# A change to a kernel

A Trainium2 kernel in Tile. Each change is traced through the code before it is run; then its result is given, and at the end why.

## The inputs

From the reference program:

~~~python
D_MODEL = 1024
BATCH = 1
SEQ = 256
DEPTH = 2
HEAD_DIM = 64
HEADS_PER_GROUP = 8
DILATION_GROUPS = ((128, 1), (512, 4), (2048, 16))
N_GROUPS = len(DILATION_GROUPS)
N_ATTN_HEADS = N_GROUPS * HEADS_PER_GROUP
QKV_WIDTH = N_ATTN_HEADS * HEAD_DIM
ATTN_OUT = HEADS_PER_GROUP * HEAD_DIM
CONV_WIDTH = D_MODEL
CONV_K = 3
D_FF = ((8 * D_MODEL // 3) + 127) // 128 * 128
IN_WIDTH = 3 * QKV_WIDTH + 3 * CONV_WIDTH + 2 * D_MODEL
NUM_BUCKETS = 32
MAX_DISTANCE = 2048
BLOCK = 128
N_SUB = 3
EPS = 1e-6
NEG_INF = -1e30
MLSTM_INNER = 2 * D_MODEL
MLSTM_HEADS = 4
MLSTM_HEAD_DIM = MLSTM_INNER // MLSTM_HEADS
MLSTM_CONV = 4
QKV_BLOCK = 4
MLSTM_CHUNK = 128
S5_GROUP = 16
S5_GROUPS = D_MODEL // S5_GROUP
S5_STATE = 64
S5_CHUNK = 128
DT_MIN = 0.001
DT_MAX = 0.1
D_FF_2 = 2816
N_EXPERTS = 8
TOP_K = 2
N_EVEN = (DEPTH + 1) // 2
N_ODD = DEPTH // 2
DEEPNORM_ALPHA = (2 * DEPTH) ** 0.25
DEEPNORM_BETA = (8 * DEPTH) ** -0.25
LN_EPS = 1e-5
_drawn_inputs = setup_inputs
def setup_inputs(seed=0):
    out = dict(first_inputs(seed))
    for name, value in second_inputs(seed + 1).items():
        if name != "x":
            out[name + "_2"] = value
    return out
def setup_inputs(seed=0):
    import zlib
    import numpy as np
    out = dict(_drawn_inputs(seed))
    spreads = {}
    factors = {'ada_b_2': 3.736,
     'ln_mix_g_2': 3.49,
     'ln_mix_b_2': 3.45,
     'ln_ffn_g_2': 3.708,
     'ln_ffn_b_2': 3.578,
     'mlstm_conv_b_2': 8.0,
     'mlstm_norm_w_2': 8.0,
     'mlstm_skip_2': 8.0,
     's5_lambda_re_2': 64.0,
     's5_lambda_im_2': 64.0,
     's5_b_re_2': 64.0,
     's5_b_im_2': 62.944,
     's5_c_re_2': 41.848,
     's5_c_im_2': 59.536,
     's5_log_dt_2': 60.096,
     's5_b_glu_2': 8.0}
    for name, (base, spread) in spreads.items():
        noise = np.random.default_rng([zlib.crc32(name.encode()), seed]).standard_normal(out[name].shape)
        drawn = base * np.exp(spread * noise) if base else spread * noise
        out[name] = __import__('jax').numpy.asarray(drawn.astype(out[name].dtype))
    for name, factor in factors.items():
        out[name] = (out[name] * factor).astype(out[name].dtype)
    return out
~~~

## The kernel

This version passes the check below. Parts that the changes do not touch are left out, as marked.

~~~python
import math
from contextlib import ExitStack
import numpy as np
import concourse.bass as bass
import concourse.tile as tile
from concourse import mybir
from concourse._compat import with_exitstack
import concourse._compat as _compat
def _quiet(msg, *args, **kwargs):
    pass
_compat.warn_once_per_call_stack = _quiet
_compat.log.warn_once_per_call_stack = _quiet
F32 = mybir.dt.float32
F32R = mybir.dt.float32r
I32 = mybir.dt.int32
AF = mybir.ActivationFunctionType
OP = mybir.AluOpType
AX = mybir.AxisListType
P = 128
D = 1024
T = 256
NT = 2
KD = D // P
FF = 2816
KF = FF // P
NEG = -1e30
ALPHA = 4.0 ** 0.25
RAW = 3
RING = 6
LAG = 1
EDGE = 5
TR = 5
LEAD = 4
# ... lines 34 to 50 stand in the diff
class Load:
    def __init__(self, src, kt, w):
        self.src, self.kt, self.w, self.raw, self.index = src, kt, w, None, None
        self.early = False
class Part:
    def __init__(self, load, k0, kt, job, kind="mm"):
        self.load, self.k0, self.kt, self.job, self.kind = load, k0, kt, job, kind
        self.hi = self.lo = None
def weave(main, extra, first=0, last=4):
    n, m = len(main), len(extra)
    out, j = [], 0
    span = n - first - last
    for i, b in enumerate(main):
        if b.k0 == 0:
            while j < m and i >= first + (j + 1) * span / (m + 1):
                out.append(extra[j])
                j += 1
        out.append(b)
    return out + extra[j:]
class Kern:
    def __init__(self, ctx, tc, a, out):
        self.tc, self.nc, self.a, self.out = tc, tc.nc, a, out
        self.n = 0
        self.tc = tc
        sb = lambda name, bufs=1: ctx.enter_context(tc.tile_pool(name=name, bufs=bufs))
        self.pc = sb("consts")
        self.pt = sb("temps")
        self.pp = ctx.enter_context(tc.tile_pool(name="psum", bufs=8, space=bass.MemoryType.PSUM))
        self.pd = ctx.enter_context(tc.tile_pool(name="dram", bufs=1, space=bass.MemoryType.DRAM))
        ctx.enter_context(tc.manual_schedule())
        self.ctx = ctx
        self.pw_ctx = None
        self.arena(16)
        self.weights(RAW, RING)
        self.stream, self.loads, self.dma_ptr, self.conv_ptr = [], [], 0, 0
        self.lead, self.oldest, self.stop = LEAD, 0, None
        self.starting = True
        self.later, self.acc_next = [], []
        self.jobs = 0
        self.bg = []
        self.bg_rate = 0.0
        self.bg_acc = 0.0
        self.pending = None
        self.st, self.half_done = {}, set()
    def weights(self, raw, ring):
        if self.pw_ctx:
            self.pw_ctx.close()
        self.pw_ctx = ExitStack()
        self.pw = self.pw_ctx.enter_context(self.tc.tile_pool(name=self.nm("wts"), bufs=1))
        self.raws, self.ring = raw, ring
    def psum(self, shape, name="ps"):
        return self.pp.tile(shape, F32, tag="ps", name=self.nm(name))
    def nm(self, s):
        self.n += 1
        return f"{s}_{self.n}"
    def arena(self, n):
        self.pa = self.ctx.enter_context(self.tc.tile_pool(name="arena", bufs=n))
        self.pa_n = n
    def ar(self, shape, dt=F32, name="ar"):
        return self.pa.tile(shape, dt, tag="ar", name=self.nm(name), bufs=self.pa_n)
    def t2(self, shape, dt=F32, name="t2"):
        return self.pt.tile(shape, dt, tag="t2", name=self.nm(name), bufs=8)
    def k1(self, shape, dt=F32, name="k1"):
        return self.pt.tile(shape, dt, tag="k1", name=self.nm(name), bufs=4)
    def b3(self, name):
        return self.pt.tile([P, 768], F32, tag="b3", name=self.nm(name), bufs=4)
    def sm(self, shape, name="sm", dt=F32):
        return self.pt.tile(shape, dt, tag="sm", name=self.nm(name), bufs=16)
    def add(self, parts):
        for b in parts:
            b.index = len(self.stream)
            self.stream.append(b)
            if b.load.index is None:
                b.load.index = len(self.loads)
                self.loads.append(b.load)
    def dma(self):
        b = self.loads[self.dma_ptr]
        self.dma_ptr += 1
        if b.raw is None:
            self.load(b)
    def load(self, b):
        if b.early:
            n = b.kt // 2
            b.raw = [self.ar([P, 1024], F32, "raw") for _ in range(2)]
            for h, r in enumerate(b.raw):
                self.nc.sync.dma_start(r.rearrange("p (k n) -> p k n", k=n), b.src[:, h * n:h * n + n])
            return
        b.raw = self.pw.tile([P, 2048], F32, tag="raw", name=self.nm("raw"), bufs=self.raws)
# ... lines 139 to 147 stand in the diff
        nc = self.nc
        b = self.stream[self.conv_ptr]
        self.conv_ptr += 1
        while self.dma_ptr < min(self.window(b.load.index), self.stop or len(self.loads)):
            self.dma()
        if b.kind == "mm":
            w, n = b.load.w, b.kt * b.load.w
            raw = b.load.raw[b.k0 > 0] if b.load.early else b.load.raw[:, b.k0 * w:b.k0 * w + n]
            hi = self.pw.tile([P, 1024], F32R, tag="hi", name=self.nm("hi"), bufs=self.ring)
            lo = self.pw.tile([P, 1024], F32R, tag="lo", name=self.nm("lo"), bufs=self.ring)
            nc.scalar.copy(hi[:, :n], raw)
            nc.vector.tensor_tensor(lo[:, :n], raw, hi[:, :n].bitcast(F32), op=OP.subtract)
            b.hi = hi[:, :n].rearrange("p (k n) -> p k n", k=b.kt)
            b.lo = lo[:, :n].rearrange("p (k n) -> p k n", k=b.kt)
        elif b.kind == "use":
            b.job(b.load.view[:, b.k0:b.k0 + b.kt])
    def fetch(self, load):
        while self.dma_ptr <= load.index:
            self.dma()
        return load.view
    def ahead(self, part):
        self.conv_ptr = part.index + 1
        while self.dma_ptr < min(self.window(part.load.index + 1), self.stop or len(self.loads)):
            self.dma()
    def ensure(self, b):
        k, lead = b.index, self.lead
        room = self.ring - sum(p.kind == "mm" for p in self.stream[self.oldest:k + 1])
        lead = min(lead, room)
        while k + 1 < len(self.stream) and self.stream[k + 1].kind != "raw" and lead:
            if self.stop and self.stream[k + 1].load.index >= self.stop:
                break
            k += 1
            lead -= self.stream[k].kind == "mm"
        while self.conv_ptr <= k:
            self.conv()
    def defer(self, fn, n=2):
        self.later.append((self.jobs + n, fn))
    def go(self, gen, n=2):
        def step():
            for wait in gen:
                self.defer(step, wait)
                return
        self.defer(step, n)
    def until(self, ready):
        while not ready():
            x = min(self.later, key=lambda x: x[0])
            self.later.remove(x)
            x[1]()
    def acc_defer(self, fn, n):
        def now():
            if now in self.acc_next:
                self.acc_next.remove(now)
            if not done:
                done.append(1)
                fn()
        done = []
        self.acc_next.append(now)
        self.defer(now, n)
    def tick(self):
        self.jobs += 1
        due = [x for x in self.later if x[0] <= self.jobs]
        self.later = [x for x in self.later if x[0] > self.jobs]
        for _, fn in due:
            fn()
        self.bg_acc += self.bg_rate
        while self.bg_acc >= 1 and self.bg:
# ... lines 214 to 231 left out
    def bg_drain(self):
        while self.bg:
            self.bg_step()
    def flush(self):
        while self.later:
# ... lines 237 to 239 left out
    def job(self, b, t):
        self.ensure(b)
        b.job(t, b.hi, b.lo)
        self.tick()
    def phase(self, blocks, post, trans=None):
        n = len(blocks)
        a = b = 0
        while b < n:
# ... lines 248 to 273 left out
    def split_ps(self, hi, lo, ps):
        self.nc.scalar.copy(hi, ps)
        self.nc.vector.tensor_tensor(lo, ps, hi.bitcast(F32), op=OP.subtract)
    def wide_blocks(self, w, K, cols, x, done):
        parts = []
        for c0, cw, key in cols:
            kt = 2048 // cw
            ps = {}
            def job(t, hi, lo, k0, n, cw=cw, key=key, ps=ps):
# ... lines 283 to 285 left out
                for k in range(n):
                    kk = k0 + k
                    self.mm3(ps[t][:, :cw], xh(kk), xl(kk), hi[:, k], lo[:, k], kk == 0, kk == K - 1)
                if k0 + n == K:
                    done(t, key, ps[t][:, :cw])
            for k0 in range(0, K, kt):
                load = Load(w[k0 * P:(k0 + kt) * P, c0:c0 + cw].rearrange("(k p) n -> p k n", p=P), kt, cw)
                for h in range(2):
                    n = kt // 2
                    parts.append(Part(load, h * n, n, lambda t, hi, lo, k=k0 + h * n, n=n, job=job: job(t, hi, lo, k, n)))
        return parts
    def deep_blocks(self, w, K, x, ps, done=None):
        parts = []
        def job(t, hi, lo, kk):
# ... lines 300 to 302 left out
            for h in range(2):
                s = slice(h * 512, (h + 1) * 512)
                self.mm3(ps[t][h], xh(kk), xl(kk), hi[:, 0, s], lo[:, 0, s], kk == 0, kk == K - 1)
            if kk == K - 1 and done:
                done(t)
        for k0 in range(0, K, 2):
            load = Load(w[k0 * P:(k0 + 2) * P, :].rearrange("(k p) n -> p k n", p=P), 2, D)
            for h in range(2):
                parts.append(Part(load, h, 1, lambda t, hi, lo, k=k0 + h: job(t, hi, lo, k)))
# ... lines 312 to 350 left out
    def ada(self, w, cs, c0, fin):
        box = {}
        parts = []
        for k0 in range(0, KD, 2):
            def job(raw, k0=k0):
                nc = self.nc
                for k in range(2):
                    s = cs[:, k0 + k:k0 + k + 1]
                    if k0 + k == 0:
                        while self.acc_next and not self.starting:
                            self.acc_next.pop(0)()
                        if self.starting:
                            box[0] = self.ar([P, D], F32, "acc")
                        else:
                            box[0] = self.pt.tile([P, D], F32, tag="acc", name=self.nm("acc"), bufs=1)
                        nc.vector.tensor_scalar(box[0], raw[:, 0], s, None, op0=OP.mult)
                    else:
                        nc.vector.scalar_tensor_tensor(box[0], raw[:, k], s, box[0], op0=OP.mult, op1=OP.add)
                if k0 + 2 == KD:
                    self.acc_defer(lambda: fin(box[0]), 4)
            load = Load(w[k0 * P:(k0 + 2) * P, c0:c0 + D].rearrange("(k p) n -> p k n", p=P), 2, D)
            parts.append(Part(load, 0, 2, job, "use"))
        return parts
    def col_sum(self, acc):
        if self.starting:
            s = self.psum([P, KD])
            for f in range(KD):
                self.nc.tensor.matmul(s[:, f:f + 1], acc[:, f * P:(f + 1) * P], self.ones[:, :1], start=True, stop=True)
            return s
        s = self.pt.tile([P, KD], F32, tag="m8", name=self.nm("m8"), bufs=4)
        for k0 in (0, 4):
            self.nc.vector.tensor_reduce(s[:, k0:k0 + 4], self.transposed(acc[:, k0 * P:], 4), axis=AX.X, op=OP.add)
        return s
    def ada_scalars(self, key, w, cs, c0, bias, g=None, plus=False):
        def fin(acc):
            nc = self.nc
            t = bias
            nc.vector.tensor_tensor(t, self.col_sum(acc), bias, op=OP.add)
            if plus and g is not None:
# ... lines 390 to 392 left out
            self.mods[key] = t
        return self.ada(w, cs, c0, fin)
    def ada_gate(self, key, w, cs, c0, bias, scale, plus):
        def fin(acc):
            nc = self.nc
            d = [self.t2([P, 4, P]) for _ in range(2)]
            for f in range(KD):
                nc.vector.scalar_tensor_tensor(d[f // 4][:, f % 4], self.ident, bias[:, f:f + 1],
                                               acc[:, f * P:(f + 1) * P], op0=OP.mult, op1=OP.add)
            t = self.pt.tile([P, D], F32, tag="gate", name=self.nm("gate"), bufs=1)
            def spread():
                for h in range(2):
                    s = slice(h * 512, (h + 1) * 512)
# ... lines 406 to 408 left out
            self.defer(spread, 6)
            self.mods[key] = t
        return self.ada(w, cs, c0, fin)
    def gate_rows(self, i, part, scale):
        nc = self.nc
        vec = self.mods["v2", i, part]
# ... lines 415 to 421 left out
        t = self.pt.tile([P, D], F32, tag="gate", name=self.nm("gate"), bufs=1)
        for h in range(2):
            nc.scalar.activation(t[:, h * 512:(h + 1) * 512], ps[h], AF.Copy, scale=scale, bias=scale)
        self.mods["g2", i, part] = t
    def ada_second(self, i, part, what):
# ... lines 427 to 432 left out
        if what == "gate":
            return self.ada_gate(("g2", i, part), w, cs, (c + 2) * D, b(c + 2), 1.0 if part else 0.5, 1.0)
# ... lines 435 to 440 left out
        def scale_fin(acc):
            nc = self.nc
            one = b(c + 1)
            nc.vector.tensor_tensor(one, self.col_sum(acc), one, op=OP.add)
            nc.vector.tensor_scalar(one, one, 1.0, None, op0=OP.add)
            nc.vector.tensor_tensor(g, one, g, op=OP.mult)
            self.mods["A2", i, part] = g
        def shift_fin(acc):
            nc = self.nc
            t = b(c)
            nc.vector.tensor_tensor(t, self.col_sum(acc), t, op=OP.add)
            if bb is not None:
                nc.vector.tensor_tensor(bb, b(c + 1), bb, op=OP.mult)
                nc.vector.tensor_tensor(t, t, bb, op=OP.add)
            self.mods["sh2", i, part] = t
        return self.ada(w, cs, (c + 1) * D, scale_fin) + self.ada(w, cs, c * D, shift_fin)
    def ada_first(self, l, s, what):
        a = self.a
        w, cs = a["ada_w"][l], self.cs[0]
        if what == "gate":
# ... lines 461 to 467 left out
    def rms(self, t, dst):
        nc = self.nc
        ss = self.sm([P, 4])
        for h in range(2):
            s = slice(h * 512, (h + 1) * 512)
# ... lines 473 to 481 left out
    def to_feature(self, src, K, dst, A=None, sh=None):
        nc = self.nc
        split = []
        for k0 in range(0, K, 4):
# ... lines 486 to 489 left out
            s = slice(k0, k0 + kn)
            if A is None:
# ... lines 492 to 511 left out
    def enter_first(self, l, s):
        xn = {}
        def prep(t):
            xn[t] = self.ar([P, D], F32, "xn")
            self.rms(t, xn[t])
        def trans(t):
            self.to_feature(xn[t], KD, self.new_xT(t), self.mods["A", l, s], self.mods["sh", l, s])
# ... lines 519 to 523 left out
    def enter_second(self, i, part, last=False):
        nc = self.nc
        xn, box = {}, {}
        a = self.a
        def prep(t):
# ... lines 529 to 534 left out
            xn[t] = self.ar([P, D], F32, "xn")
            if (i, part) == (0, 0):
                self.rms(t, xn[t])
            else:
                self.ln(t, xn[t])
        def trans(t):
            if not last:
                self.to_feature(xn[t], KD, self.new_xT(t), self.mods["A2", i, part], self.mods["sh2", i, part])
            if last:
                keep(t)
            else:
                self.defer(lambda: keep(t), 12 - 4 * t)
        def keep(t):
            nc.vector.tensor_tensor(self.x[t], xn[t], box["g"], op=OP.mult)
# ... lines 549 to 576 left out
    def residual2(self, t, ps, gate):
        nc = self.nc
        for h in range(2):
            s = slice(h * 512, (h + 1) * 512)
            y = self.t2([P, 512])
            nc.vector.tensor_tensor(y, ps[h], gate[:, s], op=OP.mult)
            nc.vector.scalar_tensor_tensor(self.x[t][:, s], self.x[t][:, s], ALPHA, y, op0=OP.mult, op1=OP.add)
    def residual(self, t, ps, gate):
        nc = self.nc
        for h in range(2):
            s = slice(h * 512, (h + 1) * 512)
            y = self.t2([P, 512])
            nc.vector.tensor_tensor(y, ps[h], gate[:, s], op=OP.mult)
# ... lines 590 to 595 left out
    def ffn(self, wg, wu, wd, slots=False, x=None):
# ... lines 597 to 601 left out
        box = {}
        ps = {}
        def done(t, key, p):
# ... lines 605 to 615 left out
            def tr():
# ... lines 617 to 620 left out
                hi, lo = (v[:, i:i + n, t * P:(t + 1) * P] for v in hT[k0 // per])
                self.split_ps(hi, lo, pt[:, :n])
            self.defer(tr, TR)
# ... lines 624 to 633 left out
    def bias_table(self):
# ... lines 635 to 648 left out
        self.defer(put, 12)
    def transposed(self, src, n, by=None):
        ps = self.psum([P, 4, P])
        for k in range(n):
            s = src[:, k * P:(k + 1) * P]
            if by is None:
# ... lines 655 to 663 left out
    def attention(self, qT, kT, vt, o):
# ... lines 665 to 667 left out
        def load(h):
            bias[h] = self.b3("bias").rearrange("p (g k) -> p g k", g=3)
            b = self.btab
            nc.gpsimd.dma_start(bias[h], bass.AP(tensor=b.tensor, offset=b.offset + h * 384,
                                                 ap=[[1, P], [8 * 384, 3], [1, T]]))
# ... lines 673 to 690 left out
        def turn(h, t):
# ... lines 692 to 694 left out
            for i0 in range(0, len(parts), 4):
                part = parts[i0:i0 + 4]
                ps = self.psum([P, 4, P])
                for i, (g, kb) in enumerate(part):
# ... lines 699 to 702 left out
        def mix(h, t):
            pT, m, parts = st.pop((h, t))
            ps = self.psum([P, 64])
            for i, (g, kb) in enumerate(parts):
# ... lines 707 to 709 left out
        load(0)
        n = len(units)
        for i in range(n + 2):
            if i < n:
                if units[i][1] == 0 and units[i][0] + 1 < 8:
                    load(units[i][0] + 1)
# ... lines 716 to 721 left out
    def mixer(self, l):
        nc, a = self.nc, self.a
        qT, kT, vt, uT, zT, oT, held = {}, {}, {}, {}, {}, {}, {}
        thc, tha = {}, {}
        o = [None]
        def done(t, key, ps):
            what, j = key
            tc = slice(t * P, (t + 1) * P)
            if what in "qk":
# ... lines 731 to 738 left out
                self.defer(tr, 2)
            elif what == "v":
# ... lines 741 to 743 left out
                if j == 2 and t == 1:
# ... lines 745 to 748 left out
                    self.defer(start, 1)
# ... lines 750 to 752 left out
            elif what == "ch":
# ... lines 754 to 760 left out
                self.defer(tr, 3)
# ... lines 762 to 788 left out
        q, k, v = (cols(1536 * i, c, 3) for i, c in enumerate("qkv"))
        cb, cc, ch, gc, ga = (cols(4608 + 1024 * i, c, 2) for i, c in enumerate(("cb", "cc", "ch", "gc", "ga")))
# ... lines 791 to 799 left out
        def conv_done(t):
            for h in range(2):
                s = slice(h * 512, (h + 1) * 512)
# ... lines 803 to 814 left out
        def post1(t):
            for h in range(2):
                s = slice(h * 512, (h + 1) * 512)
# ... lines 818 to 823 left out
    def mlstm(self):
        nc, a = self.nc, self.a
        DH = 512
        xmT, xcT, zT, oT, zdone, box, vv, qk = {}, {}, {}, {}, {}, {}, {}, {}
        pso = {}
        mul, add = OP.mult, OP.add
        def prepare():
# ... lines 831 to 833 left out
            G = c2[:, 512:].rearrange("p (i j g) -> p i j g", i=2, j=16)
# ... lines 835 to 909 left out
        def head(h):
            G, bd = box["G"], box.pop(("bd", h))
            if h == 0:
                box["gate"] = self.psum([P, 4, NT, 8])
            for t in range(NT):
                n = 0
                for f in range(4):
                    for i, src in enumerate((xcT, xmT)):
                        nc.tensor.matmul(box["gate"][:, h, t], src[h][:, f, t * P:(t + 1) * P],
# ... lines 919 to 923 left out
            for i, to in enumerate((q, k)):
# ... lines 925 to 946 left out
        def rows():
            gate = self.t2([P, NT, 8])
            nc.vector.tensor_reduce(gate, box["gate"].rearrange("p h t g -> p t g h"), axis=AX.X, op=add)
            for t in range(NT):
                nc.vector.tensor_tensor(gate[:, t], gate[:, t], box["b"], op=add)
            yield 1
            r4 = [t[:4, i * T:(i + 1) * T] for t in (self.b3("row"), self.b3("row")) for i in range(3)]
            for c in range(2):
                ps = self.psum([4, NT, P])
                for t in range(NT):
                    nc.tensor.transpose(ps[:, t], gate[:, t, c * 4:c * 4 + 4], self.ident)
# ... lines 958 to 983 left out
            for i, r in enumerate((C, e)):
# ... lines 985 to 991 left out
        def weigh(h):
            while zdone.get(h, 0) < NT or h // 2 not in qk:
# ... lines 994 to 1038 left out
            for t in range(NT):
                tc = slice(t * P, (t + 1) * P)
# ... lines 1041 to 1066 left out
    def s5_prepare(self):
        nc, a = self.nc, self.a
        mul, add, sub = OP.mult, OP.add, OP.subtract
        tt, ts, stt = nc.vector.tensor_tensor, nc.vector.tensor_scalar, nc.vector.scalar_tensor_tensor
# ... lines 1071 to 1089 left out
        for c in (6.28125, 0.0019350051879882812, 3.0199159819567e-07):
            stt(th, k, -c, th, op0=mul, op1=add)
# ... lines 1092 to 1141 left out
        def halves(dst, in0, in1, op):
            for g in range(2):
                p = slice(g * 64, (g + 1) * 64)
                tt(dst[p, :, g], in0[p], in1[p], op=op)
        for q in range(8):
            bl = slice(4 * q, 4 * q + 4)
# ... lines 1148 to 1172 left out
            for i, (x, y, op) in enumerate(((br, bi, sub), (bi, br, add))):
# ... lines 1174 to 1180 left out
            for i, (x, y, op) in enumerate(((Br, Bi, sub), (Bi, Br, add))):
# ... lines 1182 to 1193 left out
            for g in range(2):
                p = slice(g * 64, (g + 1) * 64)
                for i, x in enumerate((B[:, 0], B[:, 1], cr, ci)):
# ... lines 1197 to 1238 left out
    def s5_parts(self):
        a = self.a
        R = {}
        parts = []
        for q in range(4):
            parts.append(Part(Load(self.dC[:, 4 * q:4 * q + 4].rearrange("p b i n -> p b (i n)"), 4, 3 * P), 0, 4, None, "raw"))
        R["C"] = list(parts)
        self.s5R = R
        box = {}
        def done(t, key, ps):
            which, j = key
            s = slice(j * 512, (j + 1) * 512)
# ... lines 1251 to 1253 left out
            if which == 0:
                nc.vector.tensor_tensor(y, y, self.mods["g2", 1, 0][:, s], op=OP.mult)
# ... lines 1256 to 1259 left out
            nc.vector.scalar_tensor_tensor(x, x, ALPHA, v, op0=OP.mult, op1=OP.add)
# ... lines 1261 to 1268 left out
        for p in (mm[2], mm[6]):
            p.load.early = True
        order = [0, 1, 4, 5, 2, 6, 3, 7]
        return parts, [mm[i] for i in order] + mm[8:]
    def enter_s5(self):
        nc = self.nc
        E, box = {}, {}
        self.s5U = box
        def prep(t):
            if t == 0:
# ... lines 1279 to 1285 left out
                box["gate"] = self.gate_rows(1, 0, 0.5)
                next(box["gate"])
# ... lines 1288 to 1291 left out
            else:
                def blocks(src, b0, n, i):
                    v = self.pw.tile([P, n, src.shape[2], P], F32, tag="lo" if i % 2 else "hi", name=self.nm("s5"), bufs=self.ring)
# ... lines 1295 to 1299 left out
            for h in range(2):
                for i in range(2):
                    p = slice(64 * i, 64 * i + 64)
# ... lines 1303 to 1305 left out
        def trans(t):
            if t == 0:
                AB = self.pt.tile([P, 2, 4, KD], F32, tag="s5ab", name="s5ab", bufs=1)
                for i, v in enumerate((self.mods["A2", 1, 0], self.mods["sh2", 1, 0])):
# ... lines 1310 to 1315 left out
            else:
                for _ in box["gate"]:
                    pass
            o = slice(64 - 64 * t, 128 - 64 * t)
# ... lines 1320 to 1322 left out
    def s5(self):
        nc, a = self.nc, self.a
        mul, add = OP.mult, OP.add
# ... lines 1326 to 1342 left out
        halves = slice(0, 64), slice(64, P)
# ... lines 1344 to 1360 left out
        def states(n, v):
            h, s = n // 2, slice(8 * (n % 2), 8 * (n % 2) + 8)
# ... lines 1363 to 1381 left out
        def gelu(q):
            y, v = ys.pop(q), self.t2([P, 2, T])
            act(v, y.rearrange("p k i c -> p k (i c)"), AF.Gelu_apprx_tanh)
            for t in range(NT):
                hi, lo = (self.s5g[t][q // 2][:, i, 2 * q % 4:2 * q % 4 + 2] for i in range(2))
                vt = v[:, :, t * P:(t + 1) * P]
                nc.scalar.copy(hi, vt)
                tt(lo, vt, hi.bitcast(F32), op=OP.subtract)
        def outputs(n, js):
            h, w = n // 2, (U[n // 2], *X[n // 2])
            if n < 2:
                C = [self.fetch(part.load).rearrange("p b (i n) -> p b i n", i=3) for part in R["C"][2 * n:2 * n + 2]]
# ... lines 1394 to 1402 left out
            for b in range(4):
                for k in range(2):
                    for i in range(4):
                        mm(ys[n][32 * b:32 * b + 32, k, i], 4 * k + b, slice(32 * i, 32 * i + 32), i + k == 0, i + k == 4)
# ... lines 1407 to 1417 left out
        for n in range(4):
            outputs(n, (0,))
            states(n, v[n])
            if n == 2:
                rows = [self.rows(a[f"ln_ffn_{c}_2"][0]) for c in "gb"]
                for b in self.loads:
                    if b.early and b.index < (self.stop or len(self.loads)):
                        self.load(b)
# ... lines 1426 to 1434 left out
        self.defer(lambda: gelu(3), 5)
        for t in range(NT):
            self.defer(lambda t=t: keep(t), 6 + 2 * t)
    def moe_parts(self, state):
        a = self.a
        parts = []
        for e in range(8):
# ... lines 1442 to 1445 left out
            def job(t, hi, lo, run=last.job, e=e, ps=ps):
                run(t, hi, lo)
                self.moe_out(state, e, ps[0])
            last.job = job
            if e < 7:
                mid = mine[len(mine) // 2]
                def job(t, hi, lo, run=mid.job, e=e):
                    run(t, hi, lo)
# ... lines 1454 to 1461 left out
    def enter_moe(self):
        nc, a = self.nc, self.a
        box = self.moe_in = {"xn": {}}
        def prep(t):
# ... lines 1466 to 1472 left out
            box["xn"][t] = self.pt.tile([P, D], F32, tag="xT", name=self.nm("xn"), bufs=4)
            self.ln(t, box["xn"][t])
        def trans(t):
            A, sh = self.mods["A2", 1, 1], self.mods["sh2", 1, 1]
            ps = [self.transposed(box["xn"][t][:, k0 * P:], 4) for k0 in (0, 4)]
            us = []
            for h in range(2):
                u = self.t2([P, 4, P])
                for k in range(4):
                    kk = 4 * h + k
                    if h:
                        nc.scalar.activation(u[:, k], ps[h][:, k], AF.Identity, scale=A[:, kk:kk + 1], bias=sh[:, kk:kk + 1])
                    else:
                        nc.vector.tensor_scalar(u[:, k], ps[h][:, k], A[:, kk:kk + 1], sh[:, kk:kk + 1],
                                                op0=OP.mult, op1=OP.add)
                us.append(u)
            pr = self.psum([P, 8])
            for k in range(KD):
                nc.tensor.matmul(pr, us[k // 4][:, k % 4], box["wr"][:, k], start=k == 0, stop=k == KD - 1)
            nc.vector.tensor_copy(box["lg"][:, t], pr)
            hi, lo = (self.ar([P, D], F32R, "xs") for _ in range(2))
            nc.scalar.copy(hi, box["xn"][t])
            if t == 0:
                nc.vector.tensor_tensor(lo, box["xn"][t], hi.bitcast(F32), op=OP.subtract)
            box.setdefault("xs", []).append((hi, lo))
        return prep, trans
    def moe_route(self, state):
        nc, a = self.nc, self.a
        tt, ts, stt = nc.vector.tensor_tensor, nc.vector.tensor_scalar, nc.vector.scalar_tensor_tensor
        box = self.moe_in
        c1, iota, below, lg = (box[k] for k in ("c", "iota", "below", "lg"))
        xs = box["xs"]
        r = c1[:, 64:64 + 14 * NT * 8].rearrange("p (i t e) -> p i t e", i=14, t=NT)
        desc, eq, w, oh1, oh2, l2, G, hot, S, pr1 = (r[:, i] for i in range(10))
        m1, m2, mx, th = (r[:, 10 + i, 0, :NT] for i in range(4))
        wide = lambda v: v[:, :, None].to_broadcast([P, NT, 8])
        for t in range(NT):
            ts(desc[:, t], iota[:, :8], -1.0, 8.0, op0=OP.mult, op1=OP.add)
        for l, m, oh in ((lg, m1, oh1), (l2, m2, oh2)):
            nc.vector.tensor_reduce(m, l, axis=AX.X, op=OP.max)
            tt(eq, l, wide(m), op=OP.is_equal)
            tt(w, eq, desc, op=OP.mult)
            nc.vector.tensor_reduce(mx, w, axis=AX.X, op=OP.max)
            tt(oh, w, wide(mx), op=OP.is_equal)
            if l is lg:
                stt(l2, oh, NEG, lg, op0=OP.mult, op1=OP.add)
        tt(hot, oh1, oh2, op=OP.add)
        tt(xs[1][1], box["xn"][1], xs[1][0].bitcast(F32), op=OP.subtract)
        pk = self.psum([P, 3, 8])
        nc.tensor.matmul(pk[:, 0], below, hot[:, 0], start=True, stop=True)
        nc.tensor.matmul(pk[:, 1], self.ones, hot[:, 0], start=True, stop=False)
        nc.tensor.matmul(pk[:, 1], below, hot[:, 1], start=False, stop=True)
        for t in range(NT):
            nc.tensor.matmul(pk[:, 2], self.ones, hot[:, t], start=t == 0, stop=t == NT - 1)
        stt(S, pk[:, :2], 1.0, hot, op0=OP.add, op1=OP.mult)
        ts(S, S, 1.0, None, op0=OP.subtract)
        acc = [self.ar([P, D], F32, "acc") for _ in range(NT)]
        cnt = self.sm([P, 4], "cnt", I32)[:, :1]
        state.update(xs=xs, S=S, G=G, iota=iota, cnt=cnt, into=acc)
        def weights():
            nc.vector.tensor_reduce(cnt, pk[:, 2], axis=AX.X, op=OP.max)
            tt(th, m1, m2, op=OP.subtract)
            nc.scalar.activation(th, th, AF.Tanh, scale=0.5)
            ts(m1, th, 0.5, 0.5, op0=OP.mult, op1=OP.add)
            ts(m2, th, -0.5, 0.5, op0=OP.mult, op1=OP.add)
            tt(oh1, oh1, wide(m1), op=OP.mult)
            tt(oh2, oh2, wide(m2), op=OP.mult)
            tt(G, oh1, oh2, op=OP.add)
        def keep(t):
# ... lines 1542 to 1549 stand in the diff
    def moe_gather(self, state, e):
        nc = self.nc
        A, sh = self.mods["A2", 1, 1], self.mods["sh2", 1, 1]
        both = self.pt.tile([P, 2, NT, P], F32R, tag="b3", name=self.nm("both"), bufs=4)
        to, back = both[:, 0], both[:, 1]
        for t in range(NT):
            nc.vector.tensor_scalar(to[:, t], state["iota"], state["S"][:, t, e:e + 1], None, op0=OP.is_equal)
        yield
        x = [self.pt.tile([P, KD, P], F32R, tag="xT", name=self.nm("xe"), bufs=4) for _ in range(2)]
        for k0 in range(0, KD, 4):
            ps = self.psum([P, 4, P])
            for k in range(4):
                f = slice((k0 + k) * P, (k0 + k + 1) * P)
                n = 0
                for t in range(NT):
                    for v in state["xs"][t]:
                        nc.tensor.matmul(ps[:, k], v[:, f], to[:, t], start=n == 0, stop=n == 3)
                        n += 1
            u = self.t2([P, 4, P])
            for k in range(4):
                kk = k0 + k
                nc.scalar.activation(u[:, k], ps[:, k], AF.Identity, scale=A[:, kk:kk + 1], bias=sh[:, kk:kk + 1])
            s = slice(k0, k0 + 4)
            nc.scalar.copy(x[0][:, s], u)
            nc.vector.tensor_tensor(x[1][:, s], u, x[0][:, s].bitcast(F32), op=OP.subtract)
            yield
        ps = self.psum([P, NT, P])
        for t in range(NT):
            nc.tensor.transpose(ps[:, t], to[:, t].bitcast(F32), self.ident)
        nc.scalar.copy(back, ps)
        state["x", e] = x
        state["back", e] = back
    def moe_out(self, state, e, ps):
        nc = self.nc
        y = [self.ar([P, D], F32R, "ye") for _ in range(2)]
        back = state.pop(("back", e))
        into = state["into"]
        if into is self.x:
            u = [self.t2([P, 512]) for _ in range(2)]
            for h in range(2):
                nc.vector.tensor_tensor(u[h], ps[h], self.mods["g2", 1, 1][:, h * 512:(h + 1) * 512], op=OP.mult)
            ps = u
        for h in range(2):
            s = slice(h * 512, (h + 1) * 512)
            self.split_ps(y[0][:, s], y[1][:, s], ps[h])
        first = e == 0 and into is not self.x
        def scatter():
            for h in range(2):
                for t in range(NT):
                    s = slice(h * 512, (h + 1) * 512)
                    p = self.psum([P, 512])
                    nc.tensor.matmul(p, back[:, t], y[0][:, s], start=True, stop=False)
                    nc.tensor.matmul(p, back[:, t], y[1][:, s], start=False, stop=True)
                    g, acc = state["G"][:, t, e:e + 1], into[t][:, s]
                    if first:
# ... lines 1605 to 1620 stand in the diff
            if i == 0 and self.conv_ptr < parts[0].index + 3:
                for _ in range(3):
                    self.conv()
        for p in parts:
            self.oldest = p.index
            self.job(p, 0)
        self.flush()
    def leave(self):
        nc = self.nc
        g, b = (self.rows(self.a[f"ln_ffn_{c}_2"][1], q) for c, q in (("g", nc.sync), ("b", nc.scalar)))
        stt = nc.vector.scalar_tensor_tensor
        ms = [self.ln_stats(t) for t in range(NT)]
        for t in range(NT):
            m, dram = ms[t], self.out[0].rearrange("(c i) d -> i c d", i=4)
            for h in range(2):
                s = slice(h * 512, (h + 1) * 512)
                x = self.x[t][:, s]
                stt(x, x, m[:, 0:1], g[:, s], op0=OP.subtract, op1=OP.mult)
                stt(x, x, m[:, 3:4], b[:, s], op0=OP.mult, op1=OP.add)
                for i, q in enumerate((nc.sync, nc.scalar)):
                    q.dma_start(dram[2 * t + i][:, s], self.x[t][64 * i:64 * i + 64, s])
    def moe_rest(self, state):
        nc, tc = self.nc, self.tc
        n = nc.values_load(state["cnt"][0:1, 0:1], min_val=0, max_val=T)
        with tc.If(n > SLOTS):
            nc.vector.tensor_scalar(state["S"], state["S"], float(SLOTS), None, op0=OP.subtract)
            rest = dict(state)
            old = self.stream, self.loads, self.dma_ptr, self.conv_ptr
            self.stream, self.loads, self.dma_ptr, self.conv_ptr = [], [], 0, 0
            parts = self.moe_parts(rest)
            self.add(parts)
            self.moe(parts, rest)
            self.stream, self.loads, self.dma_ptr, self.conv_ptr = old
def _buckets():
    rel = 255 - np.arange(384)
    exact = 16
    d = np.maximum(rel, 1).astype(np.float32)
    large = exact + (np.log(d / exact) / np.log(2048 / exact) * (32 - exact)).astype(np.int32)
    bucket = np.where(rel < exact, np.maximum(rel, 0), np.minimum(large, 31))
    one_hot = (bucket[None] == np.arange(32)[:, None]).astype(np.float32)
    band = np.zeros((3, 8, 384), np.float32)
    for g, (window, step) in enumerate(((128, 1), (512, 4), (2048, 16))):
        seen = (rel >= 0) & (rel % step == 0) & (rel <= window)
        band[g, :, ~seen] = NEG
    return one_hot, band.reshape(24, 384)
def _vectors(inputs):
    cols, off, n = [], {}, 0
    def put(name, v):
        nonlocal n
        v = np.ascontiguousarray(v).reshape(-1, P).T
        off[name] = n
        n += v.shape[1]
        cols.append(v)
    for name in ("c", "c_2", "ada_b", "norm_g", "conv_w", "final_g", "ada_b_2", "ln_mix_g_2", "ln_mix_b_2",
                 "ln_ffn_g_2", "ln_ffn_b_2", "mlstm_conv_w_2", "mlstm_conv_b_2", "mlstm_norm_w_2", "mlstm_skip_2"):
        put(name, inputs[name])
    dt = np.broadcast_to(np.asarray(inputs["s5_log_dt_2"]).reshape(64, 1), (64, 64))
    for name, v in (("s5_lambda_re_2", inputs["s5_lambda_re_2"]), ("s5_lambda_im_2", inputs["s5_lambda_im_2"]),
                    ("s5_log_dt_2", dt)):
        put(name, v)
    put("half", np.full(P, -0.5, np.float32))
    return np.ascontiguousarray(np.concatenate(cols, 1)), off
@with_exitstack
def tile_two_blocks(ctx: ExitStack, tc: tile.TileContext, a: dict, out: bass.AP, lo=0, upto=99):
    m = Kern(ctx, tc, a, out)
    m.mods, m.xT = {}, {}
    m.consts(lo > 6)
    m.dram_s5()
    subs = ([(0, l, s) for l in range(2) for s in range(3)] + [(1, i, p) for i in range(2) for p in range(2)])
    subs = subs[lo:upto]
    mod = lambda u, what: (m.ada_second if u[0] else m.ada_first)(*u[1:], what)
    enter = lambda u: (m.enter_second if u[0] else m.enter_first)(*u[1:])
    pre = mod(subs[0], "in")
    if subs[0] == (1, 1, 0):
        pre += mod(subs[0], "vector") + (mod(subs[1], "in") + mod(subs[1], "vector") if subs[1:] else [])
    m.add(pre)
    steps = []
    units, early = 8, []
    s5 = m.s5_prepare() if (1, 1, 0) in subs else None
    ffns = [i for i, u in enumerate(subs) if u in ((0, 0, 0), (0, 0, 2), (0, 1, 0), (0, 1, 2), (1, 0, 1))]
    if s5 and not ffns:
        for _ in s5:
            m.flush()
    for i, u in enumerate(subs):
# ... lines 1705 to 1712 stand in the diff
            prep, trans = m.enter_s5()
        else:
            prep, trans = enter(nxt) if nxt else m.enter_second(u[1] + u[2], 1 - u[2], True) if u[0] else (None, None)
        _, l, s = u
        before = None
        if u[0] == 0 and s == 1:
            b1, post1, trans1, parts, ps = m.mixer(l)
            m.add(weave(b1, extra))
            m.add(parts)
            steps.append(lambda b1=b1, post1=post1, trans1=trans1: m.phase(b1, post1, trans1))
        elif u == (1, 0, 0):
            parts, ps, prepare = m.mlstm()
            early.append(prepare())
            def before():
                for _ in early.pop() if early else ():
                    m.flush()
            m.add(weave(parts, extra))
        elif u == S5:
            raw, parts = m.s5_parts()
            m.add(raw)
            m.add(parts)
            ps = None
            def before(first=i == 0):
                if first:
                    prep, trans = m.enter_s5()
                    for t in range(NT):
                        prep(t)
                    trans(0)
                    m.pending = lambda: trans(1)
                m.pending()
# ... lines 1743 to 1751 stand in the diff
            state = {}
# ... lines 1753 to 1760 stand in the diff
                    prep, trans = m.enter_moe()
                    for t in range(NT):
                        prep(t)
                        trans(t)
                else:
                    m.pending()
                    m.pending = None
                m.weights(MOE_RAW, MOE_RING)
                m.stop = None
                while m.dma_ptr < m.window(m.stream[m.conv_ptr].load.index):
                    m.dma()
                m.moe_route(state)
                m.go(m.gate_rows(1, 1, 1.0), 100)
                m.moe(parts, state)
                m.moe_rest(state)
                m.leave()
            steps.append(step)
            continue
        else:
            if u[0] == 0:
                w = a["ffn_w_gate"][l, s // 2], a["ffn_w_up"][l, s // 2], a["ffn_w_down"][l, s // 2]
            else:
                w = a["ffn_w13_2"][0, :, :FF], a["ffn_w13_2"][0, :, FF:], a["ffn_w2_2"][0]
            def before(left=len(ffns) - ffns.index(i), nxt=nxt):
                nonlocal units
                m.bg_rate = 0.26 if units == 8 or nxt == (1, 0, 0) else 0.2
                if s5 and units:
                    n = min(2, units) if left > 1 else units
                    units -= n
                    m.bg.append(m.units(s5, n))
                if nxt == (1, 0, 0):
                    m.bg.append(early.pop())
                m.bg_acc = -8 * m.bg_rate
            parts, ps = m.ffn(*w)
            m.add(weave(parts, extra))
        def post(t, ps=ps, gate=("g2" if u[0] else "g", l, s), prep=prep, res=m.residual2 if u[0] else m.residual):
            if ps:
                res(t, ps[t], m.mods[gate])
            if prep:
                prep(t)
        def step(before=before, parts=parts, post=post, trans=trans):
            if before:
                before()
            m.phase(parts, post, trans)
            m.bg_drain()
            m.flush()
        steps.append(step)
    first = subs[0][:2] != (1, 1)
    if first:
        prep, trans = enter(subs[0])
    if not first:
        m.more_consts()
    while m.conv_ptr < len(pre):
        if first and m.conv_ptr == 1:
            m.load_x(0)
        if first and m.conv_ptr == 3:
            prep(0)
        if first and m.conv_ptr == 6:
            m.flush()
        m.conv()
    if first:
        m.load_x(1)
        m.conv()
# ... lines 1824 to 1847 left out
def kernel(lo=0, upto=99, **inputs):
# ... lines 1849 to 1856 left out
    at = np.arange(P)
    after = np.where(at[:, None] > at[None], np.float32(NEG), np.float32(0))
# ... lines 1859 to 1878 left out
    with tile.TileContext(nc) as tc:
        tile_two_blocks(tc, a, out, lo, upto)
    r = run_bass_kernel_spmd(nc, [{f"in_{n}_dram": v for n, v in arrays.items()}], core_ids=[0])
    return r.results[0]["out_0_dram"]
~~~

## The check

Each version is built for the chip and then run in the instruction-level simulator with its race detector on. The run must end, and the outputs must be finite and agree with the reference within bounds. A version can fail by a data race, a semaphore race, a deadlock, NaN or inf, wrong values, a read of memory that it has not written, or a refusal by the build. The simulator fills memory that was never written with NaN and refuses most reads of bytes that still belong to an earlier tile. Tile gives a tile its slot at its first write; tiles of one tag take their slots in the order in which the code first writes them, while other ready work may be reordered; a deadlock over slots is found when the kernel is built.

## Change 1, to the kernel above

~~~diff
--- before.py
+++ after.py
@@ -34,17 +34,17 @@
 MOE_LEAD = 3
 MOE_RAW = 5
 MOE_RING = 4
-MOE_EARLY = 4
+MOE_EARLY = 3
 SLOTS = 128
 PLAN = {
     (0, 0, 0): [((0, 0, 0), "gate"), ((0, 0, 1), "in")],
-    (0, 0, 1): [((0, 0, 1), "gate"), ((1, 1, 0), "vector"), ((1, 1, 0), "in"), ((0, 0, 2), "in")],
+    (0, 0, 1): [((0, 0, 1), "gate"), ((1, 1, 0), "vector"), ((0, 0, 2), "in")],
     (0, 0, 2): [((0, 0, 2), "gate"), ((0, 1, 0), "in")],
     (0, 1, 0): [((0, 1, 0), "gate"), ((0, 1, 1), "in")],
-    (0, 1, 1): [((0, 1, 1), "gate"), ((1, 1, 1), "vector"), ((1, 0, 1), "in"), ((0, 1, 2), "in")],
+    (0, 1, 1): [((0, 1, 1), "gate"), ((1, 1, 1), "vector"), ((0, 1, 2), "in")],
     (0, 1, 2): [((0, 1, 2), "gate"), ((1, 0, 0), "in")],
-    (1, 0, 0): [((1, 0, 0), "gate")],
-    (1, 0, 1): [((1, 0, 1), "gate"), ((1, 1, 1), "in")],
+    (1, 0, 0): [((1, 0, 0), "gate"), ((1, 0, 1), "in")],
+    (1, 0, 1): [((1, 0, 1), "gate"), ((1, 1, 0), "in"), ((1, 1, 1), "in")],
     (1, 1, 0): [],
     (1, 1, 1): [],
 }
@@ -139,9 +139,9 @@
         b.view = b.raw[:, :b.kt * b.w].rearrange("p (k n) -> p k n", k=b.kt)
         self.nc.sync.dma_start(b.view, b.src)
     def window(self, i):
-        n = self.raws
-        while n and i < len(self.loads):
-            n -= not self.loads[i].early
+        n = [self.raws, MOE_EARLY]
+        while i < len(self.loads) and n[self.loads[i].early]:
+            n[self.loads[i].early] -= 1
             i += 1
         return i
     def conv(self):
@@ -1542,8 +1542,8 @@
             if t == 0:
                 box["rows"] = self.rows(a["ln_mix_g_2"][1]), self.rows(a["ln_mix_b_2"][1])
             g, b = box["rows"]
-            stt(self.x[t], box["xn"][t], ALPHA, g, op0=OP.mult, op1=OP.mult)
-            stt(self.x[t], b, ALPHA, self.x[t], op0=OP.mult, op1=OP.add)
+            nc.gpsimd.tensor_tensor(self.x[t], box["xn"][t], g, op=OP.mult)
+            nc.gpsimd.tensor_tensor(self.x[t], self.x[t], b, op=OP.add)
         self.defer(weights, 4)
         for t in range(NT):
             self.defer(lambda t=t: keep(t), 12 + 8 * t)
@@ -1605,16 +1605,16 @@
                         nc.vector.tensor_scalar(acc, p, g, None, op0=OP.mult)
                     else:
                         nc.vector.scalar_tensor_tensor(acc, p, g, acc, op0=OP.mult, op1=OP.add)
-        def add(t, h):
-            s = slice(h * 512, (h + 1) * 512)
-            acc, x = into[t][:, s], self.x[t][:, s]
-            nc.vector.tensor_tensor(acc, acc, self.mods["g2", 1, 1][:, s], op=OP.mult)
-            nc.vector.tensor_tensor(x, x, acc, op=OP.add)
         self.defer(scatter, 6)
         if e == 6 and into is not self.x:
             state["into"] = self.x
             for i in range(4):
-                self.defer(lambda i=i: add(i // 2, i % 2), 8 + 2 * i)
+                self.defer(lambda i=i: self.moe_add(into, i // 2, i % 2), 10 + 10 * i)
+    def moe_add(self, acc, t, h):
+        nc, s = self.nc, slice(h * 512, (h + 1) * 512)
+        acc, x = acc[t][:, s], self.x[t][:, s]
+        nc.vector.tensor_tensor(acc, acc, self.mods["g2", 1, 1][:, s], op=OP.mult)
+        nc.vector.scalar_tensor_tensor(x, x, ALPHA, acc, op0=OP.mult, op1=OP.add)
     def moe(self, parts, state):
         self.lead = MOE_LEAD
         for i, _ in enumerate(self.moe_gather(state, 0)):
@@ -1705,8 +1705,6 @@
         nxt = subs[i + 1] if i + 1 < len(subs) else None
         S5, MOE = (1, 1, 0), (1, 1, 1)
         extra = [p for v, what in PLAN[u] if v in subs for p in mod(v, what)]
-        if lo and (1, 0, 1) == u:
-            extra += mod(S5, "in") + mod(MOE, "in")
         if nxt == MOE:
             prep, trans = m.enter_moe()
         elif nxt == S5:
@@ -1743,9 +1741,8 @@
                 m.pending = None
                 m.s5()
                 def early():
-                    for b in m.loads:
-                        if b.early and b.raw is None:
-                            m.load(b)
+                    for b in m.loads[m.stop + MOE_RAW:m.stop + MOE_RAW + MOE_EARLY]:
+                        m.load(b)
                 m.defer(early, 16)
                 m.s5b = [m.rows(a["s5_b_glu_2"][0, D * c:D * c + D]) for c in range(2)]
         elif u == MOE:
@@ -1753,8 +1750,8 @@
             parts = m.moe_parts(state)
             if steps:
                 m.stop = len(m.loads)
-                for p in parts[2 * MOE_RAW:2 * (MOE_RAW + MOE_EARLY)]:
-                    p.load.early = True
+                for i, p in enumerate(parts[::2]):
+                    p.load.early = i % (MOE_RAW + MOE_EARLY) >= MOE_RAW
             m.add(parts)
             def step(parts=parts, state=state, first=i == 0):
                 if first:
~~~

### Trace

1. The hunks in order.
 - Constants: `MOE_EARLY` 4 to 3. `PLAN` moves the (1,1,0) "in" and (1,0,1) "in" column sums later and always puts (1,1,0) "in" and (1,1,1) "in" under (1,0,1).
 - `window`: separate budgets, `self.raws` for normal loads and `MOE_EARLY` for early ones.
 - `keep`: two GpSimd `tensor_tensor` on `self.x[t]`, without ALPHA.
 - `moe_out`: `add` becomes `moe_add`, with ALPHA, deferred 10, 20, 30, 40 jobs.
 - Step set-up: the `lo` special case goes.
 - `early()`: loads the slice `stop+5 : stop+8`.
 - MoE loads: every one with `i % 8 >= 5` is early, so it uses two tiles of tag "ar" (16 slots) in place of one "raw" tile.

2. ALPHA. Before: x = ALPHA·xn·g, then + ALPHA·b. Now x = xn·g + b, and `moe_add` forms x·ALPHA + acc. Does any expert add to x before that? Experts 0 to 6 scatter into `acc`; expert 7 goes into x. A part carries 1024 elements per partition, so an expert has about 3·8·2816/1024 = 66 parts and jobs. The last add comes 40 jobs after expert 6, while expert 7's `moe_out` comes after about 66 and its scatter 6 later. Expert 6's own scatter, at 6, precedes the first add at 10. `moe_rest` copies a state whose `into` is already `self.x`, so ALPHA is not applied twice. The values close.

3. GpSimd operands: `self.x[t]`, `box["xn"][t]` and the rows `g`, `b`, which `self.rows` fills and `leave` requests on DMA queues. The Trainium skill says DMA cannot reach PSUM, so these are SBUF. The two instructions share partitions, and each Q7 core keeps its own 16. Tile orders the GpSimd reads against the later reuse of the "xT" slots. Closed.

4. `PLAN` order. (1,0,1) "in" is consumed on entry after (1,0,0), and now runs within (1,0,0). (1,1,0) and (1,1,1) "in" run within (1,0,1), before `enter_s5` and `enter_moe` use them. The "vector" parts of (1,1,0) remain in (0,0,1). `weave` places all 20 extra accumulation parts before the final blocks, and `acc_next` empties the single "acc" slot before the next first write. Extra transposes in the mLSTM take PSUM tiles that a reduce frees at once. The mLSTM lines that hold banks are left out, so its peak cannot be formed. No fault is shown here.

5. `window`, by hand. Let MoE loads be 0..32 for expert 0, with 5, 6, 7, 13, 14, 15, 21, 22, 23, 29, 30, 31 early.
 - `window(0)`: 0 to 4 spend five normal, 5 to 7 spend three early; result 8.
 - `window(1)`: 1 to 4 and 8 spend five, 5 to 7 three; result 9.
 - `window(18)`: 18, 19, 20, 24, 25 and 21, 22, 23; result 26.
 Every eight consecutive loads hold five and three, so the window is always eight. The "raw" tag needs five slots and has `MOE_RAW = 5`. That tag closes.

6. `early()`: `m.stop` is the index of the first MoE load; during S5, `conv` and `ahead` stop there, so these three have no `raw` yet. Then `dma()` skips them by `if b.raw is None`. No double load. The S5 early loads are at most two, below the limit of three.

7. Can the arena hold the recurring early loads? Each one runs `b.raw = [self.ar([P, 1024], F32, "raw") for _ in range(2)]`. At the start of any conversion of load j the window holds three early loads, including j if j is early. So six "ar" tiles are pending almost throughout the experts. Before, only the first four MoE loads after the initial five were early, and their tiles disappeared after about 18 parts.

8. Other long-lived "ar" tiles during an expert:
 - `hi, lo = (self.ar([P, D], F32R, "xs") ...)` for two t: 4, read by every gather to expert 7.
 - `acc = [self.ar([P, D], F32, "acc") for _ in range(NT)]`: 2, live to the adds after expert 6.
 - The hidden activations: `hi, lo = (v[:, i:i + n, ...] for v in hT[k0 // per])`, for KF = 22 blocks, two parts, 128 columns: 22·128·4·2 = 22528 bytes per partition. In 4096-byte slots that is at least 5.5, so 6 slots.
 The line allocating `hT` is left out. Could another pool carry it? Weights: 5·8 + 4·2·4 = 72 KiB. Arena 64, t2 about 16, xT 16, b3 12, x 8, gate and acc 8: 196 KiB of about 208, before k1, sm and constants. Another 22 KiB does not fit, which points strongly to the arena; the ordinary FFN, with twice the columns, needs it even more.

9. The sum when the last hT pair is first written: 4 xs + 2 acc + 6 hT + 6 early = 18, against 16 slots. Do the hT pairs overlap in life? The down product starts after the wide blocks. Columns 2048 to 2559 give k 16 to 19, so the third pair is first written while k 0 to 7 is still unread. All three pairs are live.
 The passing version at that point has 4 + 2 + 6 = 12. At its start it has 8 early + 4 + 2 = 14 and one hT pair, 16 at most. Those totals agree with the bound of 16.

10. Can a wait resolve the excess? With 4 xs, 2 acc, 4 hT and 6 early occupying 16, the third pair's write is `self.nc.scalar.copy(hi, ps)` in `split_ps`. A free slot needs an early tile to be converted, by `nc.scalar.copy(hi[:, :n], raw)` of a later `conv`, or an hT pair to be read by down matmuls that need later h tiles written or later conversions. Under `manual_schedule` those conversions follow in the same ScalarE stream, and the Trainium skill, on PSUM, gives ScalarE a strict FIFO. The copy would wait on an instruction behind it. Whether this copy or an early load asks for the seventeenth slot first is open; if it is this copy, the later conversions depend on it. That is a cycle over slots.

11. Weighing: values, GpSimd legality, the raw count and the early slice close. The strongest finding is the arena: 18 live tiles in 16 slots in expert 0, on every schedule, provided hT stands in that arena, as the space sum implies. The allocation line itself is not printed, so some doubt remains. The forecast is a slot deadlock found at build. If hT were elsewhere, the riskiest access would be expert 7's add into x, closed by 40 < 66 jobs.

Verdict before the run: it deadlocks (chance of passing: 38 in 100).

### Result

The version deadlocked.

~~~text
DeadlockException: Deadlock detected!
Tile hT_3688_18999 (needed by I-19109, InstTensorCopy from kernel.py::275) is waiting for a slot of tag 'ar' of pool 'arena' (bufs=16); all of that tag's slots are held by acc_3309_17447, acc_3310_17448, hT_3576_18563, hT_3577_18564, hT_3629_18771, hT_3630_18772, raw_3683_18982, raw_3684_18983, raw_3697_19044, raw_3698_19045, raw_3704_19081, raw_3705_19082, xs_3290_17355, xs_3291_17356, xs_3300_17407, xs_3301_17408.
Tile raw_3716_19147 (needed by I-19148, InstDMACopy from kernel.py::140) is waiting for a slot of tag 'raw' of pool 'wts_3302' (bufs=5); all of that tag's slots are held by raw_3648_18840, raw_3653_18862, raw_3660_18888, raw_3667_18920, raw_3675_18953.
If the tiles on a line above must be live at the same time, raise bufs= for their tag or give some of them another tag.
  line 1876, in kernel: with tile.TileContext(nc) as tc:
~~~

## Trying a fix

Steps 7 to 10 found it. Tag "ar" (bufs=16) is full: 4 xs, 2 acc, 4 hT and 6 raw, and hT_3688_18999 needs a slot for the third pair, at the copy in `split_ps`. The "raw" line, raw_3716_19147 against five held, follows. `MOE_EARLY = 3` with the recurring early pattern overfills the arena; it must leave two slots.

~~~diff
--- before.py
+++ after.py
@@ -35,5 +35,5 @@
 MOE_RAW = 5
 MOE_RING = 4
-MOE_EARLY = 3
+MOE_EARLY = 2
 SLOTS = 128
 PLAN = {
~~~

Every seven consecutive MoE loads then hold five normal and two early ones, so the peak is 4 xs + 2 acc + 6 hT + 4 raw = 16, exactly the arena. The two "ye" come after the down product has used the first hT pairs. S5 has two early loads, equal to the new budget, and no space is added. The risks are a short-lived arena tile on a left-out line, and a race or wrong value that the build failure hid. Chance of passing: 77 in 100.

The patched version passed the check.

The run confirms that two early loads in the window, four tiles instead of six, remove the slot cycle; the patched version was not run on a chip. The patch cures the fault. It gives up one early load of look-ahead, so the window is seven loads instead of eight, and keeps the recurring pattern and the separate budgets. The other hunks passed only together, none tested alone.

## Why change 1 failed

A tile keeps its slot from its first write to its last use, so the tiles of one tag that are live together must fit its `bufs`. The rule comes from the stated check and from the message.

The failure is likely in expert 1. The acc tiles are first written by expert 0's `scatter`, and 266 names separate `acc_3310` from `hT_3576`, while successive hT pairs stand only 53 and 59 names apart.

The earlier passing kernel marked only four MoE loads early, so in experts 1 to 6 it needed 4 + 2 + 6 = 12 at this point.

On a chip. The build stops while the instructions are being ordered, so no program exists and nothing reaches a chip.

The trace in hindsight. The forecast was right. Steps 7 to 10 decided it. Step 11 is false in "in expert 0, on every schedule": the acc tiles get slots only at expert 0's `scatter`, so its third pair makes 4 + 6 + 6 = 16, which fits; expert 1 is the likely place. Step 9 errs for the same reason in "8 early + 4 + 2 = 14 and one hT pair, 16 at most": without acc that start is 12, or 14 with the pair. Step 8 inferred from a space sum, with the allocation line left out, that hT is in the arena; the message confirms it. It also settles the question left in step 10: the hT copy waits, and a "raw" load is stuck too. The patched version passed with 16 counted at the peak, which leaves no slot spare there.

To carry over. When prefetch tiles that were used once become recurring in a shared tag, recount the tag at the peak of every later round, counting each long-lived tile from its first write, and compare with bufs.
